# A change to a kernel

A Trainium2 kernel in raw Bass. Each change is traced through the code before it is run; then its result is given, and at the end why.

## The inputs

From the reference program:

~~~python
D_MODEL = 1024
BATCH = 1
SEQ = 128
DEPTH = 2
DEC_BATCH = 1
DEC_SEQ = 512
PAST_LEN = 128
GRID_W = 64
MIX_W = D_MODEL
N_GROUPS = 4
GW = MIX_W // N_GROUPS
CONV_K = 31
GLA_HEADS = 4
GLA_DK = GW // GLA_HEADS
GLA_DV = GW // GLA_HEADS
GLA_LR = 16
GLA_TAU = 16.0
GDN_HEADS = 4
GDN_DK = GW // GDN_HEADS
GDN_DV = GW // GDN_HEADS
GDN_CONV_K = 3
SC_K = 3
CHUNK = 64
D_FF = 2816
N_EXPERTS = 8
TOP_K = 2
D_FF_EXPERT = 1408
N_DENSE = (DEPTH + 1) // 2
N_MOE = DEPTH // 2
ALPHA = (2 * DEPTH) ** 0.25
BETA_INIT = (8 * DEPTH) ** -0.25
EPS = 1e-5
IN_SIZES = (GW, GW,
            GW, GW, GW, GW,
            2 * GLA_LR,
            GW, GW, GW, GW,
            GDN_HEADS,
            2 * GDN_HEADS,
            GW, GW, GW)
N_IN = 13 * GW + 2 * GLA_LR + 3 * GDN_HEADS
kernel_name = "hybrid_bidir_diffusion_trunk_step"
~~~

The reference program's inputs, by name, type and shape:

~~~text
x_prompt: float32 [1, 128, 1024]
x_sample: float32 [1, 512, 1024]
c: float32 [1, 1024]
state_gla: float32 [1, 2, 2, 4, 64, 64]
state_gdn: float32 [1, 2, 2, 4, 64, 64]
c_ctx: float32 [1024]
w_ada: float32 [2, 1024, 6144]
b_ada: float32 [2, 6144]
w_in: float32 [2, 1024, 3372]
w_out: float32 [2, 1024, 1024]
conv_w: float32 [2, 31, 256]
conv_b: float32 [2, 256]
conv_ln_g: float32 [2, 256]
conv_ln_b: float32 [2, 256]
conv_pw: float32 [2, 256, 256]
gla_w_lr: float32 [2, 2, 16, 256]
gla_b_lr: float32 [2, 2, 256]
gla_norm_g: float32 [2, 256]
gdn_conv_w: float32 [2, 3, 768]
gdn_a_log: float32 [2, 2, 4]
gdn_dt_bias: float32 [2, 2, 4]
gdn_norm_g: float32 [2, 256]
sc_conv_w: float32 [2, 3, 256]
ln1_g: float32 [2, 1024]
ln1_b: float32 [2, 1024]
ln2_g: float32 [2, 1024]
ln2_b: float32 [2, 1024]
ffn_w_gate: float32 [1, 1024, 2816]
ffn_w_up: float32 [1, 1024, 2816]
ffn_w_down: float32 [1, 2816, 1024]
moe_router: float32 [1, 1024, 8]
moe_w_gate: float32 [1, 8, 1024, 1408]
moe_w_up: float32 [1, 8, 1024, 1408]
moe_w_down: float32 [1, 8, 1408, 1024]
~~~

## The kernel

This version passes the check below. Parts that the changes do not touch are left out, as marked.

~~~python
from contextlib import ExitStack
import concourse.bass as bass
from concourse import mybir
F32 = mybir.dt.float32
BF16 = mybir.dt.bfloat16
F32R = mybir.dt.float32r
I32 = mybir.dt.int32
U32 = mybir.dt.uint32
ALU = mybir.AluOpType
ACT = mybir.ActivationFunctionType
AX = mybir.AxisListType
P = 128
class Signal:
    def __init__(self, sem):
        self.sem = sem
        self.n = 0
        self.base = 0
    def up(self, k=1):
        self.n += k
        return k
    def at(self, value):
        return self.base + value
def trunk_kernel(nc, a, out):
    DEPTH, D, N_IN = a["w_in"].shape
    CTX = a["x_prompt"].shape[1]
    LAT = a["x_sample"].shape[1]
    T = CTX + LAT
    TT = T // P
    KD = D // P
    GRID_W = 64
    ROWS = LAT // GRID_W
# ... lines 32 to 34 left out
    DK = a["state_gla"].shape[4]
    LR = a["gla_w_lr"].shape[2]
    GLA_TAU = 16.0
    CHUNK = 64
    NCH = T // CHUNK
    NE = a["moe_w_gate"].shape[1]
    FE = a["moe_w_gate"].shape[3]
    FT = FE // P
    DENSE = a["ffn_w_gate"].shape[2] // FE
    ALPHA = (2 * DEPTH) ** 0.25
    EPS = 1e-5
    QSCALE = DK ** -0.5
    SEQS = ((0, CTX), (CTX, T))
    SHORT = ((0, 512), (512, T))
    assert D == 1024 and J == 2 and H == 4 and DK == 64 and CTX == P and T == 640 and FE == 11 * P
    UW = T + 4
    names = ["aval", "agate", "gq", "gk", "gv", "gg", "lr", "dq", "dk", "dv", "dgate", "bd", "sb", "sc", "sx"]
    widths = {n: GW for n in names} | {"lr": 2 * LR, "bd": 3 * H}
    in_tiles, slot, col = [], {}, 0
# ... lines 54 to 61 left out
    U = len(in_tiles)
# ... lines 63 to 73 left out
        at, o = {}, 0
# ... lines 75 to 83 left out
    PER_EXPERT = 2 * FT + KD
    assert PER_EXPERT % RING == 0
    ctx = ExitStack()
    with ctx:
        def sb(name, shape, dt=F32):
            return ctx.enter_context(nc.sbuf_tensor(name, shape, dt))
        signals = {}
        def sem(name, l=None):
            if l is None or name not in signals:
                signals[name] = Signal(ctx.enter_context(nc.semaphore(name)))
            signals[name].base = signals[name].n
            return signals[name]
# ... lines 96 to 98 left out
        x_sum = sb("x_sum", [P, T])
        mod = sb("mod", [P, 6 * KD, 2])
# ... lines 101 to 103 left out
        ident = sb("ident", [P, P])
# ... lines 105 to 119 left out
        psum = ctx.enter_context(nc.psum_tensor("psum", [P, 4, 1024], F32))
        def bank(n):
            return psum[:, n // 2, (n % 2) * 512:(n % 2) * 512 + 512]
        ctx.enter_context(nc.allow_non_contiguous_dma(reason="small loads"))
        PADC = CONV_K // 2
# ... lines 125 to 135 stand in the diff
            mix = lower.enter_context(nc.sbuf_tensor(f"mix_{tag}", [P, KD, T], F32))
            x_rows = [h[:].rearrange("p k t -> p (k t)")[:, t * D:(t + 1) * D] for t in range(TT)]
# ... lines 138 to 160 stand in the diff
        ring_used = sem("ring_used")
# ... lines 162 to 167 left out
        for l in range(DEPTH):
            blocks = [(a["w_ada"][l], m * P, P, KD) for m in range(6 * KD)]
            parts["ada", l] = (sum(map(len, stream)), len(blocks))
            stream.append(blocks)
            blocks = [(a["w_in"][l], c, n, KD) for _, _, c, n in in_tiles]
            parts["in", l] = (sum(map(len, stream)), len(blocks))
            stream.append(blocks)
            blocks = [(a["w_out"][l], m * P, P, KD) for m in range(KD)]
# ... lines 176 to 197 left out
        def load_block(eng, n):
# ... lines 199 to 201 left out
            if flat[n] is None:
# ... lines 203 to 205 left out
                dst = ring_view(s, k)
            else:
                w, c, m, k = flat[n]
                src, dst = column_block(w, c, m), ring_view(s, k, m)
            eng.dma_start(dst, src).then_inc(ring_loaded[s].sem, 16)
        def load_ahead(eng, part, turn=0, queues=1):
            base, count = parts[part]
            for n in range(base + RING, base + count + RING):
                if n < len(flat) and n % queues == turn:
                    load_block(eng, n)
# ... lines 216 to 221 stand in the diff
                ins.then_inc(consts.sem, consts.up())
# ... lines 223 to 277 left out
                def _(sp):
                    sp.dma_start(x_rows[0], a["x_prompt"][0]).then_inc(x_in.sem, x_in.up(16))
                    sp.dma_start(h[:].rearrange("p k t -> p (k t)")[:, D:TT * D].rearrange("p (t f) -> p t f", f=D),
                                 a["x_sample"][0].rearrange("(t p) f -> p t f", p=P)).then_inc(x_in.sem, x_in.up(16))
                    for n in range(RING):
                        load_block(sp, n)
# ... lines 284 to 297 left out
                def _(act):
                    for l in range(0, DEPTH, 2):
                        for dst, src in parameter_rows(l):
                            act.dma_start(dst, src).then_inc(stage_in.sem, stage_in.up(16))
# ... lines 302 to 323 left out
                def _(act):
                    for s, n in ((0, "c_ctx"), (1, "c")):
                        nc.scalar.activation(cond[:, :, s], pb[:, 0, at_b[n]:at_b[n] + KD], ACT.Silu)
# ... lines 327 to 420 left out
                def _(dve):
                    for k in range(0, KD, 2):
                        for s, (t0, t1) in enumerate(SEQS):
                            nc.vector.tensor_scalar(h[:, k, t0:t1], x[:, k, t0:t1], mod[:, (c + 1) * KD + k, s:s + 1],
                                                    mod[:, c * KD + k, s:s + 1], ALU.mult, ALU.add)
                @block.scalar
                def _(act):
                    for k in range(1, KD, 2):
                        for s, (t0, t1) in enumerate(SEQS):
                            nc.scalar.activation(h[:, k, t0:t1], x[:, k, t0:t1], ACT.Identity,
                                                 scale=mod[:, (c + 1) * KD + k, s:s + 1],
                                                 bias=mod[:, c * KD + k, s:s + 1])
# ... lines 433 to 485 left out
                def _(sp):
                    load_ahead(sp, ("in", l))
# ... lines 488 to 688 left out
                    def turn(i):
                        if i >= 2:
                            pe.wait_ge(copied[i % 2].sem, copied[i % 2].at(i // 2))
                        for t in range(TT):
                            ins = nc.tensor.transpose(psum[:, 2 + i % 2, t * P:(t + 1) * P],
                                                      jobs[i][0][:, t * P:(t + 1) * P], ident[:])
                        ins.then_inc(turned.sem, turned.up())
# ... lines 696 to 875 left out
                def _(act):
                    for t in range(TT):
                        act.wait_ge(outs.sem, outs.at(t + 1))
                        dst = u[:, slot["gv"]:slot["gv"] + J, t * P:(t + 1) * P]
                        nc.scalar.activation(dst, bank(6 + t % 2)[:, 0:J * P].rearrange("p (j c) -> p j c", j=J),
                                                     ACT.Copy).then_inc(kept.sem, kept.up())
# ... lines 882 to 902 left out
                def _(pe):
                    for j in range(J):
                        pe.wait_ge(scalar_done.sem, scalar_done.at(j + 1))
                        for c0, c1 in SHORT:
                            ins = nc.tensor.matmul(psum[:, j, c0:c1], head_sum[:], tmp[:, j, c0:c1], start=True, stop=True)
                        ins.then_inc(tensor_done.sem, tensor_done.up())
# ... lines 909 to 1174 left out
                                    ins = nc.tensor.matmul(b2[:, hd * P:(hd + 1) * P], B["X"][:, hd, :], B["TiT"][:, hd, :],
                                                           start=True, stop=True)
# ... lines 1177 to 1205 left out
                                ins = nc.tensor.matmul(b2[r0:r0 + DK, j * DK:(j + 1) * DK], B["KD"][:, hd, :],
                                                       B["VN"][:, hd, :], start=True, stop=True)
# ... lines 1208 to 1229 left out
                            nc.scalar.activation(B["D"], B["D"], ACT.Exp).then_inc(scalar_done.sem, scalar_done.up())
# ... lines 1231 to 1265 left out
                            nc.gpsimd.tensor_tensor(B["D"], B["D"], until[:, s:s + 1, :].to_broadcast([P, H, P]), ALU.mult)\
# ... lines 1267 to 1296 left out
                            nc.vector.tensor_tensor(B["D"], v3(4 * s), gz, ALU.subtract)\
# ... lines 1298 to 1300 left out
                            nc.vector.tensor_scalar(B["D"], B["D"], 0.0, None, ALU.min)\
# ... lines 1302 to 1332 left out
                            nc.vector.tensor_tensor(B["KD"], k_tok[:, t, :].rearrange("p (h e) -> p h e", h=H), bt, ALU.mult)\
# ... lines 1334 to 1452 left out
        HALF = T // 2
# ... lines 1454 to 1457 left out
        def split_products(pair, w_high, w_low, k_tiles, high, low, before=None):
# ... lines 1459 to 1468 left out
        def project_out(l):
# ... lines 1470 to 1475 left out
            with ExitStack() as own:
                def tensor(name, shape):
                    return own.enter_context(nc.sbuf_tensor(f"out_{name}_{l}", shape, F32R))
                mh, ml = tensor("mix_high", [P, KD, T]), tensor("mix_low", [P, KD, T])
                wh, wl = tensor("weights_high", [P, 2, KD * P]), tensor("weights_low", [P, 2, KD * P])
                with nc.Block() as block:
                    @block.sync
                    def _(sp):
                        load_ahead(sp, ("out", l))
# ... lines 1485 to 1513 left out
                    def _(dve):
# ... lines 1515 to 1525 left out
                        for m in range(KD):
# ... lines 1527 to 1535 left out
                            ins.then_inc(added.sem, added.up())
                    @block.gpsimd
                    def _(pool):
                        for m in range(1, KD):
                            pool.wait_ge(added.sem, added.at(m + 1))
                            if m > 1:
                                pool.wait_ge(summed.sem, summed.at(m - 1))
# ... lines 1543 to 1548 stand in the diff
            logits = area[:, 0:TT * NE].rearrange("p (t n) -> p t n", t=TT)
# ... lines 1550 to 1552 left out
            share = area[:, 160:170].rearrange("p (i t) -> p i t", i=2)
            comb = area[:, 200:240].rearrange("p (t n) -> p t n", t=TT)
            part = area[:, 240:280].rearrange("p (t n) -> p t n", t=TT)
            numbers = area[:, 280:320].rearrange("p (t n) -> p t n", t=TT)
# ... lines 1557 to 1581 stand in the diff
                        for k in range(KD):
                            ins = nc.tensor.matmul(psum[:, 0, t * NE:(t + 1) * NE], h[:, k, t * P:(t + 1) * P],
# ... lines 1584 to 1598 left out
                    for s in range(TT):
                        nc.tensor.matmul(psum[:, 0, TT * NE:(TT + 1) * NE], ones.to_broadcast([P, P]),
                                         chosen[:, s, :], start=(s == 0), stop=(s == TT - 1))
                    nc.tensor.matmul(psum[:, 0, 512:512 + P], ones.to_broadcast([P, P]), until[:, 0, :],
# ... lines 1603 to 1618 stand in the diff
                        ins.then_inc(inner.sem, inner.up())
                        dve.wait_ge(inner.sem, inner.n)
# ... lines 1621 to 1630 left out
                    nc.vector.tensor_tensor(chosen, comb, part, ALU.add).then_inc(chosen_ready.sem, chosen_ready.up())
                    nc.vector.tensor_tensor(share[:, 1, :], top[:, :, 1], top[:, :, 0], ALU.subtract)\
                        .then_inc(lead.sem, lead.up())
                    dve.wait_ge(lead_exp.sem, lead_exp.at(1))
# ... lines 1635 to 1651 stand in the diff
                        step(nc.vector.tensor_scalar(slot_number[:, t:t + 1], psum[:, 0, 512 + P:512 + P + 1],
                                                     float(t * P), None, ALU.add))
                    full = counting.rearrange("p (b c) -> p b c", c=STEP)[:, 0:NS - 1, STEP - 1]
                    step(nc.vector.tensor_tensor(over, total.unsqueeze(2).to_broadcast([P, NE, NS - 1]),
# ... lines 1656 to 1662 stand in the diff
                        act.wait_ge(turned.sem, turned.at(t + 1))
                        nc.scalar.activation(h_rows[:, t, :], psum[:, 1 + t % 3, :], ACT.Copy)\
# ... lines 1665 to 1675 stand in the diff
            slot_taken = sem("ffn_slot_taken", l)
            high_done, low_done = sem("ffn_weights_high", l), sem("ffn_weights_low", l)
            modulated, m_high, m_low = (sem(f"ffn_{n}", l) for n in ("modulated", "trunk_high", "trunk_low"))
            x_scaled = sem("ffn_x_scaled", l)
            gates, hid, hid_high, hid_low = (sem(f"ffn_{n}", l) for n in ("gates", "hidden", "hidden_high", "hidden_low"))
            added = sem("ffn_added", l)
            summed = sem("ffn_summed", l)
            upper.close()
            lower.close()
            with ExitStack() as own:
                def tensor(name, shape, dt):
                    return own.enter_context(nc.sbuf_tensor(f"ffn_{name}_{l}", shape, dt))
# ... lines 1688 to 1696 left out
                with nc.Block() as block:
# ... lines 1698 to 1816 left out
                    def _(pool):
# ... lines 1818 to 1821 left out
                        with pool.Fori(0, turns) as e:
                            for m in range(1, KD):
                                pool.wait_ge(added.sem, e * KD + (added.base + m + 1))
                                if m > 1:
                                    pool.wait_ge(summed.sem, e * (KD - 1) + (summed.base + m - 1))
                                nc.gpsimd.tensor_tensor(x_sum[:], x[:, 0, :] if m == 1 else x_sum[:], x[:, m, :], ALU.add)\
                                    .then_inc(summed.sem, 1)
                            pool.wait_ge(summed.sem, e * (KD - 1) + (summed.base + KD - 1))
            place_lower(f"after_{l}")
# ... lines 1831 to 1857 stand in the diff
                    if i + RING < PER_EXPERT or not last:
                        src, k = expert_block(l, e + (i + RING) // PER_EXPERT, (i + RING) % PER_EXPERT)
                        eng.dma_start(ring_view(n % RING, k), src).then_inc(ring_loaded[n % RING].sem, 16)
# ... lines 1861 to 1901 stand in the diff
                            ins.then_inc(ring_used.sem, 1)
                        for m in range(KD):
                            n = base + 2 * FT + m
                            pe.wait_ge(ring_loaded[n % RING].sem, (e * (PER_EXPERT // RING) + (n // RING + 1)) * 16)
                            if m == 0:
                                pe.wait_ge(gates.sem, e * FT + FT)
                            if m >= 4:
                                pe.wait_ge(outputs_in[m % 2].sem, e * HALF + ((m - 4) // 2 + 1))
                            w = ring_view(n % RING, FT)
                            for k in range(FT):
                                if m == 0:
                                    pe.wait_ge(hid.sem, e * FT + (k + 1))
                                for c0, c1 in pieces(width):
# ... lines 1915 to 1941 stand in the diff
                            turn_or_wider(widths, 1 if widths[0] < NARROW_WIDTHS else len(widths) // 2)
                        def turn_or_wider(widths, cut):
# ... lines 1944 to 1947 left out
                                narrow_first(widths[:cut])
# ... lines 1949 to 1962 stand in the diff
                            if f >= 2:
# ... lines 1964 to 2008 stand in the diff
                            nc.vector.tensor_tensor(hidden[f], tmp[:, f % 2, :], psum[:, (2 * f + 1) % 4, 0:T],
                                                    ALU.mult).then_inc(hid.sem, 1)
# ... lines 2011 to 2041 stand in the diff
            with nc.Block() as block:
                @block.tensor
                def _(pe):
                    for t in range(TT):
                        if t >= 4:
                            pe.wait_ge(copied.sem, copied.at(t - 3))
                        for k in range(KD):
                            ins = nc.tensor.transpose(psum[:, t % 4, k * P:(k + 1) * P], x[:, k, t * P:(t + 1) * P], ident[:])
                        ins.then_inc(turned.sem, turned.up())
                @block.vector
                def _(dve):
                    for t in range(TT):
                        dve.wait_ge(turned.sem, turned.at(t + 1))
                        nc.vector.tensor_copy(rows[t], psum[:, t % 4, :]).then_inc(copied.sem, copied.up())
                @block.sync
                def _(sp):
                    for t in range(TT):
                        sp.wait_ge(copied.sem, copied.at(t + 1))
                        dst = out["yp"][0] if t == 0 else out["ys"][0, (t - 1) * P:t * P, :]
                        sp.dma_start(dst, rows[t]).then_inc(stored.sem, stored.up(16))
                    sp.wait_ge(stored.sem, stored.at(16 * TT))
# ... lines 2063 to 2095 left out
    sp, ss = inputs["x_prompt"].shape, inputs["x_sample"].shape
# ... lines 2097 to 2101 left out
~~~

## The check

Each version is built for the chip and then run in the instruction-level simulator with its race detector on. The run must end, and the outputs must be finite and agree with the reference within bounds. A version can fail by a data race, a semaphore race, a deadlock, NaN or inf, wrong values, a read of memory that it has not written, or a refusal by the build. The simulator fills memory that was never written with NaN and refuses most reads of bytes that still belong to an earlier tile.

## Change 1, to the kernel above

~~~diff
--- before.py
+++ after.py
@@ -125,11 +125,10 @@
         CW = T + PADC
         WW = 688
         STEP = P // 4
-        FEW = 2 * P
-        assert TT * D <= FT * UW and 2 * T + TT * T + 64 <= 4 * T + 4 * WW and FT + 2 * NE + 1 <= U and TT * FEW <= 2 * T
+        assert TT * D <= NE * UW and FT + 2 * NE <= U
         lower, upper = ctx.enter_context(ExitStack()), ctx.enter_context(ExitStack())
         h = mix = h_rows = u = work = tmp = wide = x_rows = conv_in = conv = hidden = None
-        weight_rows = place_rows = counting = onehot = onehot_few = places = slot_number = steps_used = y_rows = None
+        slot_number = steps_used = y_rows = x_slots = None
         def place_lower(tag):
             nonlocal h, mix, h_rows, x_rows
             h = lower.enter_context(nc.sbuf_tensor(f"h_{tag}", [P, KD, T], F32))
@@ -138,23 +137,20 @@
             h_rows = mix[:].rearrange("p k t -> p (k t)").rearrange("p (t f) -> p t f", t=TT)
         def place_upper(tag):
             nonlocal u, work, tmp, wide, conv_in, conv, hidden
-            nonlocal weight_rows, place_rows, counting, onehot, onehot_few, places, slot_number, steps_used, y_rows
+            nonlocal slot_number, steps_used, y_rows, x_slots
             u = upper.enter_context(nc.sbuf_tensor(f"u_{tag}", [P, U, UW], F32))
             work = upper.enter_context(nc.sbuf_tensor(f"work_{tag}", [P, 4 * T + 4 * WW], F32))
             tmp = work[:, 0:4 * T].rearrange("p (a t) -> p a t", a=4)
             wide = work[:, 4 * T:4 * T + 4 * WW].rearrange("p (a t) -> p a t", a=4)
             conv_in, conv = wide[:, 0:J, :], wide[:, J:2 * J, :]
             hidden = [u[:, f, 0:T] for f in range(FT)]
-            weight_rows = u[:, FT:FT + NE, 0:T]
-            place_rows = u[:, FT + NE:FT + 2 * NE, 0:T]
-            counting = u[:, FT + 2 * NE, 0:T]
-            onehot = work[:, 2 * T:2 * T + TT * T].rearrange("p (t n) -> p t n", t=TT)
-            rest = work[:, 2 * T + TT * T:4 * T + 4 * WW]
-            onehot_few = work[:, 0:TT * FEW].rearrange("p (t n) -> p t n", t=TT)
-            places = rest[:, 0:TT * (NE + 1)].rearrange("p (e t) -> p e t", t=TT)
+            def token_rows(first):
+                return u[:, first:first + NE, :].rearrange("p s w -> p (s w)")[:, 0:TT * D]\
+                    .rearrange("p (b f) -> p b f", b=TT)
+            y_rows, x_slots = token_rows(FT), token_rows(FT + NE)
+            rest = wide[:, 1, :]
             slot_number = rest[:, 48:48 + TT]
             steps_used = rest[:, 56:56 + NE].bitcast(I32)
-            y_rows = u[:].rearrange("p s w -> p (s w)")[:, 0:TT * D].rearrange("p (b f) -> p b f", b=TT)
         place_lower("first")
         place_upper("first")
         ring_loaded = [sem(f"ring_loaded{s}") for s in range(RING)]
@@ -216,6 +212,8 @@
         def block_landed(eng, n):
             eng.wait_ge(ring_loaded[n % RING].sem, ring_loaded[n % RING].at(16 * (n // RING + 1)))
         x_in = sem("x_loaded")
+        sorted_in = nc.dram_tensor("tokens_by_expert", (2 * T, D), F32).ap()
+        sorted_out = nc.dram_tensor("results_by_expert", (2 * T, D), F32).ap()
         def constants(pool):
             consts = sem("masks_built")
             def built(ins):
@@ -1543,6 +1541,12 @@
                             nc.gpsimd.tensor_tensor(x_sum[:], x[:, 0, :] if m == 1 else x_sum[:], x[:, m, :], ALU.add)\
                                 .then_inc(summed.sem, summed.up())
             place_upper(f"closing_{l}")
+        BEYOND = 2 * NE * T
+        def token_tables():
+            row_of = wide[:, 1, 400:400 + 2 * TT].bitcast(I32).rearrange("p (i t) -> p i t", i=2)
+            slot_row = wide[:, 1, 420:420 + NE * TT].bitcast(I32).rearrange("p (n t) -> p n t", n=NE)
+            share = wide[:, 0, 160:160 + 2 * TT].rearrange("p (i t) -> p i t", i=2)
+            return row_of, slot_row, share
         def route(l):
             ones = until[:, 0, P - 1:P]
             area = wide[:, 0, :]
@@ -1557,25 +1561,43 @@
             chosen = area[:, 320:360].rearrange("p (t n) -> p t n", t=TT)
             total = area[:, 360:360 + NE]
             steps = area[:, 368:368 + NE]
+            ends = wide[:, 1, 100:100 + NE]
+            starts = wide[:, 1, 110:110 + NE]
+            ones_few = wide[:, 1, 120:120 + NE]
+            position = wide[:, 1, 140:180].rearrange("p (t n) -> p t n", t=TT)
+            picked = wide[:, 1, 180:220].rearrange("p (t n) -> p t n", t=TT)
+            row_f = wide[:, 1, 220:230].rearrange("p (i t) -> p i t", i=2)
+            slot_f = wide[:, 1, 240:280].rearrange("p (n t) -> p n t", n=NE)
+            used_f = wide[:, 1, 280:320].rearrange("p (n t) -> p n t", n=NE)
+            counting = wide[:, 2, 0:T]
             NS = T // STEP
             over = area[:, 400:400 + NE * (NS - 1)].rearrange("p (n b) -> p n b", n=NE)
             numbers_built = sem("route_numbers", l)
             ranks = sem("route_ranks", l)
             ranks_read = sem("route_ranks_read", l)
             logits_ready = sem("route_logits", l)
-            spread = sem("route_spread", l)
-            spread_read = sem("route_spread_read", l)
             turned = sem("route_turned", l)
             turned_read = sem("route_turned_read", l)
+            blank = sem("route_slots_blank", l)
             lead = sem("route_lead", l)
             lead_exp = sem("route_lead_exp", l)
             inner = sem("route_inner", l)
             chosen_ready = sem("route_chosen", l)
+            sent = sem("route_rows_sent", l)
+            row_of, slot_row, _ = token_tables()
             with nc.Block() as block:
                 @block.gpsimd
                 def _(pool):
                     for n in range(NE):
                         nc.gpsimd.memset(numbers[:, :, n], float(n)).then_inc(numbers_built.sem, numbers_built.up())
+                    nc.gpsimd.memset(x_slots, 0.0).then_inc(blank.sem, blank.up())
+                    pool.wait_ge(ranks_read.sem, ranks_read.at(1))
+                    pool.wait_ge(turned_read.sem, turned_read.at(TT))
+                    for t in range(TT):
+                        for i in range(2):
+                            pool.indirect_dma_start(sorted_in, bass.IndirectOffsetOnAxis(ap=row_of[:, i, t:t + 1], axis=0),
+                                                    h_rows[:, t, :], None).then_inc(sent.sem, sent.up(16))
+                    pool.wait_ge(sent.sem, sent.at(16 * 2 * TT))
                 @block.tensor
                 def _(pe):
                     for t in range(TT):
@@ -1603,16 +1625,6 @@
                                      start=True, stop=True)
                     nc.tensor.matmul(psum[:, 0, 512 + P:512 + P + 2], until[:, 0, :], ones.to_broadcast([P, 2]),
                                      start=True, stop=True).then_inc(ranks.sem, ranks.up())
-                    pe.wait_ge(ranks_read.sem, ranks_read.at(1))
-                    pe.wait_ge(turned_read.sem, turned_read.at(TT))
-                    for i in range(2 * NE):
-                        if i >= 4:
-                            pe.wait_ge(spread_read.sem, spread_read.at(i - 3))
-                        for t in range(TT):
-                            col = comb[:, t, i // 2:i // 2 + 1] if i % 2 == 0 else places[:, i // 2, t:t + 1]
-                            ins = nc.tensor.matmul(psum[:, i % 4, t * P:(t + 1) * P], col.to_broadcast([P, P]),
-                                                   ident[:], start=True, stop=True)
-                        ins.then_inc(spread.sem, spread.up())
                 @block.vector
                 def _(dve):
                     def step(ins):
@@ -1635,17 +1647,18 @@
                     step(nc.vector.tensor_scalar(share[:, 0, :], share[:, 1, :], 1.0, None, ALU.add))
                     step(nc.vector.reciprocal(share[:, 0, :], share[:, 0, :]))
                     step(nc.vector.tensor_tensor(share[:, 1, :], share[:, 1, :], share[:, 0, :], ALU.mult))
-                    dve.wait_ge(chosen_ready.sem, chosen_ready.at(1))
-                    for dst, i in ((comb, 0), (part, 1)):
-                        step(nc.vector.tensor_tensor(dst, dst, share[:, i, :].unsqueeze(2).to_broadcast([P, TT, NE]),
-                                                     ALU.mult))
-                    step(nc.vector.tensor_tensor(comb, comb, part, ALU.add))
+                    step(nc.vector.memset(ones_few, 1.0))
                     dve.wait_ge(ranks.sem, ranks.at(1))
-                    nc.vector.memset(places[:, NE, :], 0.0)
-                    step(nc.vector.tensor_tensor(places[:, 0:NE, :].rearrange("p e t -> p t e"),
-                                                 psum[:, 0, 0:TT * NE].rearrange("p (t n) -> p t n", t=TT),
-                                                 chosen, ALU.mult))
                     step(nc.vector.tensor_copy(total, psum[:, 0, TT * NE:(TT + 1) * NE]))
+                    step(nc.vector.tensor_tensor_scan(ends, ones_few, total, 0.0, ALU.mult, ALU.add))
+                    step(nc.vector.scalar_tensor_tensor(out=starts, in0=ends, scalar=-1.0, in1=total,
+                                                        op0=ALU.add, op1=ALU.subtract))
+                    step(nc.vector.tensor_tensor(position, psum[:, 0, 0:TT * NE].rearrange("p (t n) -> p t n", t=TT),
+                                                 starts.unsqueeze(1).to_broadcast([P, TT, NE]), ALU.add))
+                    for i, own in ((0, comb), (1, part)):
+                        step(nc.vector.tensor_tensor(picked, position, own, ALU.mult))
+                        step(nc.vector.tensor_reduce(row_f[:, i, :], picked, axis=AX.X, op=ALU.add))
+                    step(nc.vector.tensor_copy(row_of, row_f))
                     for t in range(TT):
                         step(nc.vector.tensor_scalar(counting[:, t * P:(t + 1) * P], psum[:, 0, 512:512 + P],
                                                      float(t * P), None, ALU.add))
@@ -1656,7 +1669,14 @@
                                                  full.unsqueeze(1).to_broadcast([P, NE, NS - 1]), ALU.is_gt))
                     step(nc.vector.tensor_reduce(steps, over, axis=AX.X, op=ALU.add))
                     step(nc.vector.tensor_scalar(steps, steps, 1.0, float(P // STEP), ALU.add, ALU.max))
-                    nc.vector.tensor_copy(steps_used, steps).then_inc(ranks_read.sem, ranks_read.up())
+                    step(nc.vector.tensor_copy(steps_used, steps))
+                    step(nc.vector.tensor_tensor(used_f, total.unsqueeze(2).to_broadcast([P, NE, TT]),
+                                                 slot_number.unsqueeze(1).to_broadcast([P, NE, TT]), ALU.is_ge))
+                    step(nc.vector.tensor_scalar(used_f, used_f, -float(BEYOND), float(BEYOND), ALU.mult, ALU.add))
+                    step(nc.vector.tensor_tensor(slot_f, slot_number.unsqueeze(1).to_broadcast([P, NE, TT]),
+                                                 starts.unsqueeze(2).to_broadcast([P, NE, TT]), ALU.add))
+                    step(nc.vector.tensor_tensor(slot_f, slot_f, used_f, ALU.add))
+                    nc.vector.tensor_copy(slot_row, slot_f).then_inc(ranks_read.sem, ranks_read.up())
                 @block.scalar
                 def _(act):
                     for t in range(TT):
@@ -1665,11 +1685,6 @@
                             .then_inc(turned_read.sem, turned_read.up())
                     act.wait_ge(lead.sem, lead.at(1))
                     nc.scalar.activation(share[:, 1, :], share[:, 1, :], ACT.Exp).then_inc(lead_exp.sem, lead_exp.up())
-                    for i in range(2 * NE):
-                        act.wait_ge(spread.sem, spread.at(i + 1))
-                        dst = (weight_rows, place_rows)[i % 2][:, i // 2, :]
-                        nc.scalar.activation(dst, psum[:, i % 4, 0:T], ACT.Copy)\
-                            .then_inc(spread_read.sem, spread_read.up())
         def feed_forward(l):
             base, count = parts["ffn", l]
             turns = count // PER_EXPERT
@@ -1831,27 +1846,32 @@
             place_upper(f"after_{l}")
         def mixture(l):
             base, count = parts["ffn", l]
-            slot_taken = [sem(f"moe_slot_taken_by_{q}", l) for q in ("sync", "scalar")]
-            gathered = sem("moe_gathered", l)
+            slot_taken = sem("moe_slot_taken", l)
+            fetched = sem("moe_tokens_fetched", l)
+            tokens_turned = sem("moe_tokens_turned", l)
             tokens_in = [sem(f"moe_tokens_in_by_{e}", l) for e in ("scalar", "vector")]
-            few_ready = sem("moe_few_ready", l)
-            rest_ready = sem("moe_rest_ready", l)
-            place_ready = sem("moe_place_ready", l)
             gates = sem("moe_gates", l)
             hid = sem("moe_hidden", l)
             outputs_in = [sem(f"moe_outputs_in_by_{e}", l) for e in ("scalar", "vector")]
             turned = sem("moe_outputs_turned", l)
             rows_in = [sem(f"moe_rows_in_by_{e}", l) for e in ("scalar", "vector")]
-            spread = sem("moe_spread", l)
+            rows_out = sem("moe_rows_out", l)
+            choices_in = [sem(f"moe_choices_in_{t}", l) for t in range(TT)]
+            weighted, combined = sem("moe_first_weighted", l), sem("moe_combined", l)
+            back = sem("moe_sums_turned", l)
             added = sem("moe_added", l)
             x_scaled = sem("moe_x_scaled", l)
             summed = sem("moe_summed", l)
             HALF = KD // 2
+            row_of, slot_row, share = token_tables()
+            first_rows, second_rows = x_slots, h_rows
             WIDTHS = (4, 5, 6, 7, 8, 10, 12, 14, 16, 18, 20)
             NARROW_WIDTHS = 7
             assert WIDTHS[0] == P // STEP and WIDTHS[-1] == T // STEP
             def pieces(width):
                 return [(c0, min(c1, width)) for c0, c1 in SHORT if c0 < width]
+            def pair_of(b):
+                return min(b, 3)
             with nc.Block() as block:
                 def load(eng, e, i, last):
                     n = base + i
@@ -1861,41 +1881,75 @@
                 @block.sync
                 def _(sp):
                     def turn(e, last):
-                        for i in range(0, PER_EXPERT, 2):
+                        for i in range(PER_EXPERT):
                             sp.wait_ge(ring_used.sem, e * PER_EXPERT + (base + i + 1))
-                            sp.sem_inc(slot_taken[0].sem, 1)
+                            sp.sem_inc(slot_taken.sem, 1)
                             load(sp, e, i, last)
                     with sp.Fori(0, NE - 1) as e:
                         turn(e, False)
                     turn(NE - 1, True)
+                @block.gpsimd
+                def _(pool):
+                    def fetch(e):
+                        for b in range(TT):
+                            pool.indirect_dma_start(x_slots[:, b, :], None, sorted_in,
+                                                    bass.IndirectOffsetOnAxis(ap=slot_row[:, e, b:b + 1], axis=0),
+                                                    bounds_check=2 * T - 1, oob_is_err=False)\
+                                .then_inc(fetched.sem, fetched.up(16))
+                    fetch(0)
+                    for k in range(KD):
+                        nc.gpsimd.tensor_scalar(x[:, k, :], x[:, k, :], ALPHA, None, ALU.mult)\
+                            .then_inc(x_scaled.sem, x_scaled.up())
+                    for e in range(NE):
+                        pool.wait_ge(tokens_turned.sem, tokens_turned.at(TT * (e + 1)))
+                        if e + 1 < NE:
+                            pool.wait_ge(fetched.sem, fetched.at(16 * TT * (e + 1)))
+                            fetch(e + 1)
+                        for q in range(2):
+                            pool.wait_ge(rows_in[q].sem, rows_in[q].at(TT * (e + 1)))
+                        for b in range(TT):
+                            pool.indirect_dma_start(sorted_out,
+                                                    bass.IndirectOffsetOnAxis(ap=slot_row[:, e, b:b + 1], axis=0),
+                                                    y_rows[:, b, :], None, bounds_check=2 * T - 1, oob_is_err=False)\
+                                .then_inc(rows_out.sem, rows_out.up(16))
+                    pool.wait_ge(rows_out.sem, rows_out.at(16 * TT * NE))
+                    for t in range(TT):
+                        for i, dst in enumerate((first_rows, second_rows)):
+                            pool.indirect_dma_start(dst[:, t, :], None, sorted_out,
+                                                    bass.IndirectOffsetOnAxis(ap=row_of[:, i, t:t + 1], axis=0))\
+                                .then_inc(choices_in[t].sem, choices_in[t].up(16))
+                    for m in range(1, KD):
+                        pool.wait_ge(added.sem, added.at(KD + m + 1))
+                        if m > 1:
+                            pool.wait_ge(summed.sem, summed.at(m - 1))
+                        nc.gpsimd.tensor_tensor(x_sum[:], x[:, 0, :] if m == 1 else x_sum[:], x[:, m, :], ALU.add)\
+                            .then_inc(summed.sem, summed.up())
                 @block.tensor
                 def _(pe):
                     def turn(e, width):
-                        blocks = [(b, min(P, width - b * P)) for b in range((width + P - 1) // P)]
-                        pe.wait_ge(few_ready.sem, e + 1)
-                        pe.wait_ge(added.sem, e * KD)
-                        if width > FEW:
-                            pe.wait_ge(rest_ready.sem, e + 1)
-                        picks = [(0, min(width, FEW), onehot_few)] + [(max(c0, FEW), c1, onehot)
-                                                                       for c0, c1 in pieces(width) if c1 > FEW]
-                        for m in range(KD):
-                            if m >= 4:
-                                pe.wait_ge(tokens_in[m % 2].sem, e * HALF + ((m - 4) // 2 + 1))
-                            for c0, c1, pick in picks:
-                                for t in range(TT):
-                                    ins = nc.tensor.matmul(psum[:, m % 4, c0:c1], h_rows[:, t, m * P:(m + 1) * P],
-                                                           pick[:, t, c0:c1], start=(t == 0), stop=(t == TT - 1))
-                            ins.then_inc(gathered.sem, 1)
-                        pe.wait_ge(tokens_in[0].sem, e * HALF + HALF - 1)
+                        blocks = range((width + P - 1) // P)
+                        fill = TT - len(blocks)
+                        for q in range(2):
+                            pe.wait_ge(rows_in[q].sem, e * TT)
+                        pe.wait_ge(fetched.sem, e * (16 * TT) + 16 * TT)
+                        for b in blocks:
+                            if b == 4:
+                                for q in range(2):
+                                    pe.wait_ge(tokens_in[q].sem, e * TT + 4)
+                            for m in range(KD):
+                                ins = nc.tensor.transpose(psum[:, pair_of(b), m * P:(m + 1) * P],
+                                                          x_slots[:, b, m * P:(m + 1) * P], ident[:])
+                            ins.then_inc(tokens_turned.sem, 1 + (fill if b == blocks[-1] else 0))
                         for i in range(2 * FT):
                             n = base + i
                             pe.wait_ge(ring_loaded[n % RING].sem, (e * (PER_EXPERT // RING) + (n // RING + 1)) * 16)
-                            if i >= 4:
+                            if i < 4:
+                                for q in range(2):
+                                    pe.wait_ge(tokens_in[q].sem, e * TT + (max(i + 1, len(blocks)) if i < 3 else TT))
+                            else:
                                 pe.wait_ge(hid.sem, e * FT + ((i - 4) // 2 + 1))
                             w = ring_view(n % RING, KD)
                             for k in range(KD):
-                                if i == 0:
-                                    pe.wait_ge(tokens_in[k % 2].sem, e * HALF + (k // 2 + 1))
                                 for c0, c1 in pieces(width):
                                     ins = nc.tensor.matmul(psum[:, i % 4, c0:c1], w[:, k, :], h[:, k, c0:c1],
                                                            start=(k == 0), stop=(k == KD - 1))
@@ -1915,27 +1969,16 @@
                                     ins = nc.tensor.matmul(psum[:, m % 4, c0:c1], w[:, k, :], hidden[k][:, c0:c1],
                                                            start=(k == 0), stop=(k == FT - 1))
                             ins.then_inc(ring_used.sem, 1)
-                        for m in range(KD):
-                            if m < 4:
-                                pe.wait_ge(outputs_in[m % 2].sem, e * HALF + ((m + 4) // 2 + 1))
-                            else:
-                                pe.wait_ge(rows_in[m % 2].sem, e * HALF + ((m - 4) // 2 + 1))
-                            for b, n in blocks:
-                                ins = nc.tensor.transpose(psum[0:n, m % 4, b * P:(b + 1) * P],
-                                                          h[:, m, b * P:b * P + n], ident[:])
-                            ins.then_inc(turned.sem, 1)
-                        pe.wait_ge(place_ready.sem, e * TT + TT)
-                        for m in range(KD):
-                            if m < 4:
-                                pe.wait_ge(rows_in[m % 2].sem, e * HALF + ((m + 4) // 2 + 1))
-                            else:
-                                pe.wait_ge(added.sem, e * KD + (m - 3))
-                            for b, n in blocks:
-                                for c0, c1 in SHORT:
-                                    ins = nc.tensor.matmul(psum[:, m % 4, c0:c1], y_rows[0:n, b, m * P:(m + 1) * P],
-                                                           onehot[0:n, b, c0:c1], start=(b == 0),
-                                                           stop=(b == len(blocks) - 1))
-                            ins.then_inc(spread.sem, 1)
+                        for b in blocks:
+                            if b == 4:
+                                for q in range(2):
+                                    pe.wait_ge(rows_in[q].sem, e * TT + 4)
+                            for m in range(KD):
+                                if b == 0:
+                                    pe.wait_ge(outputs_in[m % 2].sem, e * HALF + (max(m, 4 + m % 2) // 2 + 1))
+                                ins = nc.tensor.transpose(psum[:, pair_of(b), m * P:(m + 1) * P],
+                                                          h[:, m, b * P:(b + 1) * P], ident[:])
+                            ins.then_inc(turned.sem, 1 + (fill if b == blocks[-1] else 0))
                     with pe.Fori(0, NE) as e:
                         used = pe.value_load(steps_used[0:1, bass.ds(e, 1)], min_val=P // STEP, max_val=T // STEP)
                         def narrow_first(widths):
@@ -1949,14 +1992,21 @@
                             with pe.Else():
                                 narrow_first(widths[cut:])
                         narrow_first(WIDTHS)
+                    for t in range(TT):
+                        pe.wait_ge(combined.sem, combined.at(t + 1))
+                        if t == 4:
+                            pe.wait_ge(added.sem, added.at(KD))
+                        for m in range(KD):
+                            ins = nc.tensor.transpose(psum[:, m // 2, (m % 2) * 512 + (t % 4) * P:(m % 2) * 512 + (t % 4 + 1) * P],
+                                                      second_rows[:, t, m * P:(m + 1) * P], ident[:])
+                        ins.then_inc(back.sem, back.up())
                 @block.scalar
                 def _(act):
-                    for k in range(KD):
-                        nc.scalar.mul(x[:, k, :], x[:, k, :], ALPHA).then_inc(x_scaled.sem, x_scaled.up())
-                    def turn(e, last):
-                        for m in range(0, KD, 2):
-                            act.wait_ge(gathered.sem, e * KD + (m + 1))
-                            nc.scalar.activation(h[:, m, :], psum[:, m % 4, 0:T], ACT.Copy)\
+                    with act.Fori(0, NE) as e:
+                        for b in range(TT):
+                            act.wait_ge(tokens_turned.sem, e * TT + (b + 1))
+                            nc.scalar.activation(h[:, 0:4, b * P:(b + 1) * P],
+                                                 bank(2 * pair_of(b)).rearrange("p (m c) -> p m c", m=4), ACT.Copy)\
                                 .then_inc(tokens_in[0].sem, 1)
                         for f in range(FT):
                             act.wait_ge(ring_used.sem, e * PER_EXPERT + (base + 2 * f + 1))
@@ -1964,45 +2014,27 @@
                                 act.wait_ge(hid.sem, e * FT + (f - 1))
                             nc.scalar.activation(tmp[:, f % 2, :], psum[:, (2 * f) % 4, 0:T], ACT.Silu)\
                                 .then_inc(gates.sem, 1)
-                            if f >= 1:
-                                load(act, e, 2 * f - 1, last)
                         for m in range(0, KD, 2):
                             act.wait_ge(ring_used.sem, e * PER_EXPERT + (base + 2 * FT + m + 1))
                             nc.scalar.activation(h[:, m, :], psum[:, m % 4, 0:T], ACT.Copy)\
                                 .then_inc(outputs_in[0].sem, 1)
-                            load(act, e, 2 * FT + m - 1, last)
-                        act.wait_ge(ring_used.sem, e * PER_EXPERT + (base + PER_EXPERT))
-                        act.sem_inc(slot_taken[1].sem, 1)
-                        load(act, e, PER_EXPERT - 1, last)
-                        for m in range(0, KD, 2):
-                            act.wait_ge(turned.sem, e * KD + (m + 1))
-                            nc.scalar.activation(y_rows[:, :, m * P:(m + 1) * P],
-                                                 psum[:, m % 4, 0:T].rearrange("p (b f) -> p b f", b=TT),
-                                                 ACT.Copy).then_inc(rows_in[0].sem, 1)
-                    with act.Fori(0, NE - 1) as e:
-                        turn(e, False)
-                    turn(NE - 1, True)
+                        act.wait_ge(rows_out.sem, e * (16 * TT))
+                        for b in range(TT):
+                            act.wait_ge(turned.sem, e * TT + (b + 1))
+                            nc.scalar.activation(y_rows[:, b, 0:512], bank(2 * pair_of(b)), ACT.Copy)\
+                                .then_inc(rows_in[0].sem, 1)
+                    for t in range(TT):
+                        act.wait_ge(choices_in[t].sem, choices_in[t].at(32))
+                        nc.scalar.activation(first_rows[:, t, :], first_rows[:, t, :], ACT.Copy, scale=share[:, 0, t:t + 1])\
+                            .then_inc(weighted.sem, weighted.up())
                 @block.vector
                 def _(dve):
-                    dve.wait_ge(x_scaled.sem, x_scaled.at(KD))
-                    def pick(e, dst, c0, c1, done):
-                        nc.vector.tensor_tensor(dst[:, :, c0:c1],
-                                                counting[:, c0:c1].unsqueeze(1).to_broadcast([P, TT, c1 - c0]),
-                                                places[:, bass.ds(e, 1), :].rearrange("p a t -> p (a t)")
-                                                .unsqueeze(2).to_broadcast([P, TT, c1 - c0]),
-                                                ALU.is_equal).then_inc(done.sem, 1)
-                    pick(0, onehot_few, 0, FEW, few_ready)
                     with dve.Fori(0, NE) as e:
-                        pick(e, onehot, FEW, T, rest_ready)
-                        for m in range(1, KD, 2):
-                            dve.wait_ge(gathered.sem, e * KD + (m + 1))
-                            nc.vector.tensor_copy(h[:, m, :], psum[:, m % 4, 0:T]).then_inc(tokens_in[1].sem, 1)
                         for b in range(TT):
-                            nc.vector.scalar_tensor_tensor(
-                                out=onehot[:, b, :], in0=place_rows[:, bass.ds(e, 1), :].rearrange("p a t -> p (a t)"),
-                                scalar=slot_number[:, b:b + 1],
-                                in1=weight_rows[:, bass.ds(e, 1), :].rearrange("p a t -> p (a t)"),
-                                op0=ALU.is_equal, op1=ALU.mult).then_inc(place_ready.sem, 1)
+                            dve.wait_ge(tokens_turned.sem, e * TT + (b + 1))
+                            nc.vector.tensor_copy(h[:, 4:8, b * P:(b + 1) * P],
+                                                  bank(2 * pair_of(b) + 1).rearrange("p (m c) -> p m c", m=4))\
+                                .then_inc(tokens_in[1].sem, 1)
                         for f in range(FT):
                             dve.wait_ge(gates.sem, e * FT + f + 1)
                             dve.wait_ge(ring_used.sem, e * PER_EXPERT + (base + 2 * f + 2))
@@ -2011,31 +2043,29 @@
                         for m in range(1, KD, 2):
                             dve.wait_ge(ring_used.sem, e * PER_EXPERT + (base + 2 * FT + m + 1))
                             nc.vector.tensor_copy(h[:, m, :], psum[:, m % 4, 0:T]).then_inc(outputs_in[1].sem, 1)
-                        for m in range(1, KD, 2):
-                            dve.wait_ge(turned.sem, e * KD + (m + 1))
-                            nc.vector.tensor_copy(y_rows[:, :, m * P:(m + 1) * P],
-                                                  psum[:, m % 4, 0:T].rearrange("p (b f) -> p b f", b=TT))\
+                        dve.wait_ge(rows_out.sem, e * (16 * TT))
+                        for b in range(TT):
+                            dve.wait_ge(turned.sem, e * TT + (b + 1))
+                            nc.vector.tensor_copy(y_rows[:, b, 512:D], bank(2 * pair_of(b) + 1))\
                                 .then_inc(rows_in[1].sem, 1)
-                        pick(e + 1, onehot_few, 0, FEW, few_ready)
-                        dve.wait_ge(added.sem, e * KD)
-                        dve.wait_ge(summed.sem, e * (KD - 1) + summed.base)
-                        for m in range(KD):
-                            dve.wait_ge(spread.sem, e * KD + (m + 1))
-                            for s, (t0, t1) in enumerate(SEQS):
-                                ins = nc.vector.scalar_tensor_tensor(
-                                    out=x[:, m, t0:t1], in0=psum[:, m % 4, t0:t1], scalar=mod[:, 5 * KD + m, s:s + 1],
-                                    in1=x[:, m, t0:t1], op0=ALU.mult, op1=ALU.add)
-                            ins.then_inc(added.sem, 1)
-                @block.gpsimd
-                def _(pool):
-                    with pool.Fori(0, NE) as e:
-                        for m in range(1, KD):
-                            pool.wait_ge(added.sem, e * KD + (added.base + m + 1))
-                            if m > 1:
-                                pool.wait_ge(summed.sem, e * (KD - 1) + (summed.base + m - 1))
-                            nc.gpsimd.tensor_tensor(x_sum[:], x[:, 0, :] if m == 1 else x_sum[:], x[:, m, :], ALU.add)\
-                                .then_inc(summed.sem, 1)
-                        pool.wait_ge(summed.sem, e * (KD - 1) + (summed.base + KD - 1))
+                    for t in range(TT):
+                        dve.wait_ge(weighted.sem, weighted.at(t + 1))
+                        nc.vector.scalar_tensor_tensor(out=second_rows[:, t, :], in0=second_rows[:, t, :],
+                                                       scalar=share[:, 1, t:t + 1], in1=first_rows[:, t, :],
+                                                       op0=ALU.mult, op1=ALU.add).then_inc(combined.sem, combined.up())
+                    dve.wait_ge(x_scaled.sem, x_scaled.at(KD))
+                    dve.wait_ge(back.sem, back.at(4))
+                    for m in range(KD):
+                        for s, (t0, t1) in ((0, (0, CTX)), (1, (CTX, 4 * P))):
+                            ins = nc.vector.scalar_tensor_tensor(
+                                out=x[:, m, t0:t1], in0=bank(m)[:, t0:t1], scalar=mod[:, 5 * KD + m, s:s + 1],
+                                in1=x[:, m, t0:t1], op0=ALU.mult, op1=ALU.add)
+                        ins.then_inc(added.sem, added.up())
+                    dve.wait_ge(back.sem, back.at(5))
+                    for m in range(KD):
+                        nc.vector.scalar_tensor_tensor(
+                            out=x[:, m, 4 * P:T], in0=bank(m)[:, 0:P], scalar=mod[:, 5 * KD + m, 1:2],
+                            in1=x[:, m, 4 * P:T], op0=ALU.mult, op1=ALU.add).then_inc(added.sem, added.up())
         def finish():
             turned, copied, stored = sem("end_turned"), sem("end_copied"), sem("end_stored")
             rows = [u[:, 2 * t:2 * t + 2, :].rearrange("p s w -> p (s w)")[:, 0:D] for t in range(TT)]
~~~

### Trace

1. Hunks in order.
- Setup: the selection tensors go. `token_rows` puts `y_rows` in u slots 11..18 and `x_slots` in 19..26. `rest` becomes `wide[:, 1, :]`, and the asserts change.
- Two DRAM tensors, `sorted_in` and `sorted_out`, each (1280, 1024).
- `token_tables` gives `row_of`, `slot_row` and `share`.
- `route`: scratch in wide 1 and 2, a memset of `x_slots`, ten scatters, and the spread matmuls and copies removed. Row numbers are computed on Vector.
- `mixture`: one loading queue, a gpsimd program of fetches, scatters and gathers, PE transposes over bank pairs, and a combine at the end.

2. Layout. Does `token_rows` fit? TT*D = 5120 and NE*UW = 8*644 = 5152. The old assert already demanded U >= 28, so 27 slots fit. `hidden` takes slots 0..10, apart from both views. In wide 1 the ranges are 48:53, 56:64, 100:108, 110:118, 120:128, 140:180, 180:220, 220:230, 240:280, 280:320, 400:410 and 420:460, all disjoint and under 688. `counting` has wide 2 to itself among the printed uses. `over` ends at 400+8*19 = 552 in wide 0. `share` in `token_tables` has route's address, 160:170. `tmp` ends before `wide`.

3. Row arithmetic. `ends` is the running sum of `total`, and `starts` = ends-1-total, the exclusive sum minus 1. Ranks used to be matched against a `counting` built from `until` sums (1-based), so `position` = rank+starts is 0-based in 0..1279. `slot_number` is p+1+t*128, so slot 1 of an expert gets its first row. `used_f` is 1 when total >= slot; `-BEYOND, +BEYOND` turns that into 0, or 10240 when unused. Unused rows exceed `bounds_check` = 1279 and are skipped. The totals sum to 1280, so each `sorted_out` row is written exactly once. Integers stay below 2^24, so the int32 copies are exact.

4. Was the removed `chosen_ready` wait on Vector needed? It guarded the following in-place multiply of `comb`, which is gone. `comb` and `part` stay the two choice masks used for `picked`; PE reads `chosen`, which is not rewritten. Each new Vector operation in `route` but the last goes through `step`, which waits on `inner`. The last one, writing `slot_row`, raises `ranks_read`, and `row_of` is earlier in that chain. `position` has one PSUM input, within the rule of the Trainium skill's PSUM page.

5. Scatters in route. Pool waits for `ranks_read.at(1)` and `turned_read.at(TT)`, so indices and `h_rows` are complete. The ten DMAs share `sent`; the only wait is for the full 160, so partial completions of another DMA cannot satisfy it falsely. Rows are unique across all ten, which avoids the duplicate-index case on the DMA page. `blank` has no waiter. The memset's next consumer is in the following Block, and `project_out` likewise leaves its last Pool operation to the Block's end, but the code of that end is not printed.

6. PE turn, tokens. First trip, e=0, width 128: len 1, fill 4. It waits rows_in >= 0 and fetched >= 80, transposes block 0 into banks 0 and 1, and increments `tokens_turned` by 5. Scalar and Vector copy b=0..4 from pairs 0,1,2,3,3. Is anything unwritten read? Route's transposes filled `psum[:, 1 + t % 3, :]` across 1024 columns, and block 0 fills pair 0, so all is finite. Matmul i=0 waits tokens_in >= 1, i=1 waits 2, i=2 waits 3 and i=3 waits 5; pair 3 is read twice, so 5 is right. With width 640: b=4 waits e*5+4, which frees pair 3; i=0 waits 5, so all of `h` is in. At len 3, i=0 waits 3, covering columns up to 384.

7. Bank conflicts between readers: Scalar takes even banks and Vector odd ones. Scalar's Silu at f=0 reads banks 0 and 1 after ring_used for i=0, before which PE saw both `tokens_in` counts. Vector's f=0 read of pair 1 follows i=1, which waited 2 on both. No overlap.

8. Outputs to rows. At b=0, m=0 waits 3 on Scalar, whose third copy is m=4, the last reader of pair 0. m=1 waits 3 on Vector, m=6 and m=7 wait 4, so pairs 1..3 are free before block 1 or the final increment. Width 128: `turned` gets 5 after m=7, so reads of stale pairs by the two engines follow all output copies. b=4 waits rows_in e*5+4. The next turn's rows_in >= (e+1)*5 closes the loop.
Stale columns are only copied or multiplied, never accumulated.

9. Increments of 1+fill, from 1 to 5, on a PE instruction. The Trainium skill's overview says compute semaphores step by 1. Would the build refuse a larger step? No printed line shows such an increment in the passing version, so this stays an open risk. Counts themselves agree: 5 per turn on either path.

10. Pool program. fetch(0), then eight scalings of `x`. For e=0: tokens_turned 5, fetched 80, fetch(1), rows_in 5 both, five scatters. PE's turn 1 needs fetched 160 and rows_in 5; neither waits on PE's turn 1. Middle, e=4: Scalar waits rows_out 320 before overwriting `y_rows`; those are turns 0..3 complete, and turn 4's scatters cannot start before rows_in 25. e=7: no fetch, then rows_out 640. No cycle, and each shared DMA semaphore is awaited only at a total of everything issued.

11. `x_slots` for skipped slots holds memset zeros or earlier rows, finite. Overwrite by fetch(e+1) follows the transposes through `tokens_turned`.

12. Ring. `sp` now walks every i with wait e*PER_EXPERT+base+i+1 and loads i+RING; Scalar's odd loads are gone, so each slot is still refilled once per use. Printed lines show no waiter for either old `slot_taken`.

13. Ending. Gathers follow rows_out 640; `h_rows` was last read by scatters awaited in route, and `x_slots` by turn 7's transposes. `choices_in[t]` is awaited at 32, both DMAs. Scalar scales the first rows, Vector combines after `weighted`, PE waits `combined`, which follows both engines' last row copies. Transposes for t=0..3 fill bank m columns 0..511; Vector waits back 4 and adds columns 0:128 and 128:512. t=4 waits added 8, then writes columns 0:128; Vector waits back 5 and adds 512:640. Pool sums at added 8+m+1, ending at 16, so `x` is final. `x_scaled.at(KD)` precedes the first add.

14. Several scatters into one DRAM tensor are in flight together, told apart only by index values. The bytes are disjoint; whether the detector goes by real rows or by the whole pattern is not visible here.

15. Weighing: no count, bank or row number breaks. The riskiest new access is the `y_rows` rewrite under outstanding scatters, closed by `act.wait_ge(rows_out.sem, e * (16 * TT))` and its Vector twin. The remaining doubts are the increments above 1 and the detector's view of indirect writes. The forecast is a pass.

Verdict before the run: it passes the check (chance of passing: 76 in 100).

### Result

The version passed the check. It also gave the right result on a Trainium2 chip.

## Why change 1 passed

A near version failed with a semaphore race:

~~~text
SemaphoreRace: Activation (I-21301) waits for semaphore $228 moe_first_choice_in >= 16, which can be met by Pool (I-15366) (incremented it to 16) and also by Pool (I-15390) (incremented it to 80): on hardware the wait may pass after either.
~~~

From that version to this one:

~~~diff
--- before.py
+++ after.py
@@ -1857,5 +1857,5 @@
             rows_in = [sem(f"moe_rows_in_by_{e}", l) for e in ("scalar", "vector")]
             rows_out = sem("moe_rows_out", l)
-            first_in, second_in = sem("moe_first_choice_in", l), sem("moe_second_choice_in", l)
+            choices_in = [sem(f"moe_choices_in_{t}", l) for t in range(TT)]
             weighted, combined = sem("moe_first_weighted", l), sem("moe_combined", l)
             back = sem("moe_sums_turned", l)
@@ -1915,8 +1915,8 @@
                     pool.wait_ge(rows_out.sem, rows_out.at(16 * TT * NE))
                     for t in range(TT):
-                        for i, (dst, done) in enumerate(((first_rows, first_in), (second_rows, second_in))):
+                        for i, dst in enumerate((first_rows, second_rows)):
                             pool.indirect_dma_start(dst[:, t, :], None, sorted_out,
                                                     bass.IndirectOffsetOnAxis(ap=row_of[:, i, t:t + 1], axis=0))\
-                                .then_inc(done.sem, done.up(16))
+                                .then_inc(choices_in[t].sem, choices_in[t].up(16))
                     for m in range(1, KD):
                         pool.wait_ge(added.sem, added.at(KD + m + 1))
@@ -2025,5 +2025,5 @@
                                 .then_inc(rows_in[0].sem, 1)
                     for t in range(TT):
-                        act.wait_ge(first_in.sem, first_in.at(16 * (t + 1)))
+                        act.wait_ge(choices_in[t].sem, choices_in[t].at(32))
                         nc.scalar.activation(first_rows[:, t, :], first_rows[:, t, :], ACT.Copy, scale=share[:, 0, t:t + 1])\
                             .then_inc(weighted.sem, weighted.up())
@@ -2051,5 +2051,4 @@
                     for t in range(TT):
                         dve.wait_ge(weighted.sem, weighted.at(t + 1))
-                        dve.wait_ge(second_in.sem, second_in.at(16 * (t + 1)))
                         nc.vector.scalar_tensor_tensor(out=second_rows[:, t, :], in0=second_rows[:, t, :],
                                                        scalar=share[:, 1, t:t + 1], in1=first_rows[:, t, :],
~~~

Five pairs of gathers are issued back to back with no wait between them, so a wait here is safe only if it counts every one of these gathers that feeds its semaphore. `choices_in = [sem(f"moe_choices_in_{t}", l) for t in range(TT)]` gives each token block its own semaphore. `choices_in[t].at(32)` is the full total of its two gathers. Vector needs no wait of its own, since `weighted` rises only after Scalar has waited for both.

The near version put all five first-choice gathers on `moe_first_choice_in` and waited at `16 * (t + 1)`. The message shows a wait for 16 that Pool's I-15366 (to 16) or I-15390 (to 80, the fifth gather) can meet. The DMA page explains why: up to 16 engines finish independently and each adds 1, so parts of later gathers can make up 16 while block 0 is incomplete. `second_in` had the same pattern; the message does not name it.

The other shared counts pass the same rule. `sent` and the final `rows_out` are awaited at everything issued. `fetch(e + 1)` waits for all of `fetched` so far. Turn e's scatters need `rows_in`, which both engines raise only after waiting for `rows_out` at 80e.

The trace in hindsight. The forecast was right. Steps 10 and 13 decided it: "each shared DMA semaphore is awaited only at a total of everything issued", and `choices_in[t]` at 32, both DMAs. Step 15 ranked the `y_rows` rewrite first; the near version failed at the choice gathers, which step 13 had closed. Step 3's 1-based ranks and slot numbers rested on `until`, whose construction is left out; step 5 left the Block's end open. The pass settles, for this kernel, step 9's doubt about increments above 1 and step 14's about how the detector treats several scatters into one DRAM tensor.

To carry over. When several DMAs are issued without waits between them, check, for each wait on their semaphore, that every increment it does not count is ordered after the wait or after the increments it counts. A wait for a running multiple of 16 while later DMAs on the same semaphore, ordered after neither, can be in flight fails this, and one semaphore per separately awaited group meets it.
